# Reordered opening of the first layer: stream order, early loads, modulation columns and the split input projection across all engines

A Trainium2 kernel in raw Bass, reviewed for correctness before it was run.

## The reference

~~~python
import jax
import jax.numpy as jnp
from jax import lax
import numpy as np
D_MODEL = 1024
BATCH = 1
SEQ = 256
DEPTH = 2
GRID_W = 64
CTX_LEN = 256
HEAD_DIM = 64
N_Q_HEADS = 12
N_KV_HEADS = 4
Q_PER_KV = N_Q_HEADS // N_KV_HEADS
ATTN_WIDTH = N_Q_HEADS * HEAD_DIM
KV_WIDTH = N_KV_HEADS * HEAD_DIM
N_FOURIER_GROUPS = 4
FOURIER_GROUP_DIM = 64
FOURIER_WIDTH = N_FOURIER_GROUPS * FOURIER_GROUP_DIM
MIX_WIDTH = ATTN_WIDTH + FOURIER_WIDTH
EVEN_IN_WIDTH = ATTN_WIDTH + 2 * KV_WIDTH + FOURIER_WIDTH
EVEN_SPLITS = (ATTN_WIDTH, ATTN_WIDTH + KV_WIDTH, ATTN_WIDTH + 2 * KV_WIDTH)
CONV_WIDTH = D_MODEL
CONV_K = 3
D_FF = 2816
N_EXPERTS = 8
TOP_K = 2
D_EXPERT = 3584
Q_BLOCK = 128
ROPE_THETA = 10000.0
ROPE_AXIS_DIM = HEAD_DIM // 2
NORM_EPS = 1e-6
N_EVEN = (DEPTH + 1) // 2
N_ODD = DEPTH // 2
kernel_name = 'hybrid_fourier_gqa_shortconv_moe_dit'
def rmsnorm(x, g):
    xf = x.astype(jnp.float32)
    y = xf * lax.rsqrt(jnp.mean(xf * xf, axis=-1, keepdims=True) + NORM_EPS)
    return (y * g.astype(jnp.float32)).astype(x.dtype)
def modulate(x, g, shift, scale):
    return rmsnorm(x, g) * (1 + scale) + shift
def axial_rope_angles(n_tokens):
    rows = n_tokens // GRID_W
    row = jnp.repeat(jnp.arange(rows, dtype=jnp.float32), GRID_W)
    col = jnp.tile(jnp.arange(GRID_W, dtype=jnp.float32), rows)
    half = ROPE_AXIS_DIM // 2
    inv_freq = ROPE_THETA ** (-jnp.arange(half, dtype=jnp.float32) / half)
    return row[:, None] * inv_freq, col[:, None] * inv_freq
def rotate_axis(x, ang):
    cos = jnp.cos(ang)[None, :, None, :]
    sin = jnp.sin(ang)[None, :, None, :]
    x1, x2 = jnp.split(x, 2, axis=-1)
    return jnp.concatenate([x1 * cos - x2 * sin, x1 * sin + x2 * cos], axis=-1)
def rope_2d(x, ang_row, ang_col):
    xf = x.astype(jnp.float32)
    out = jnp.concatenate([rotate_axis(xf[..., :ROPE_AXIS_DIM], ang_row),
                           rotate_axis(xf[..., ROPE_AXIS_DIM:], ang_col)], axis=-1)
    return out.astype(x.dtype)
def heads(t, n):
    return t.reshape(t.shape[0], t.shape[1], n, HEAD_DIM)
def gqa_attend(q, k, v):
    b, lq = q.shape[0], q.shape[1]
    n_blk = lq // Q_BLOCK
    kf = k.astype(jnp.float32)
    qb = q.reshape(b, n_blk, Q_BLOCK, N_KV_HEADS, Q_PER_KV, HEAD_DIM).transpose(1, 0, 2, 3, 4, 5)
    scale = HEAD_DIM ** -0.5
    def one_block(q_blk):
        s = jnp.einsum('bqkgd,bskd->bkgqs', q_blk.astype(jnp.float32), kf) * scale
        p = jax.nn.softmax(s, axis=-1).astype(v.dtype)
        return jnp.einsum('bkgqs,bskd->bqkgd', p, v)
    o = lax.map(one_block, qb)
    return o.transpose(1, 0, 2, 3, 4, 5).reshape(b, lq, ATTN_WIDTH)
def fourier_mix(u):
    b, l = u.shape[0], u.shape[1]
    ug = u.reshape(b, l, N_FOURIER_GROUPS, FOURIER_GROUP_DIM).astype(jnp.float32)
    z = jnp.fft.fft2(ug, axes=(1, 3), norm='ortho')
    return jnp.real(z).reshape(b, l, FOURIER_WIDTH).astype(u.dtype)
def parallel_fourier_gqa(h_lat, h_ctx, w_in, q_gain, k_gain, w_out, ang_row, ang_col, ctx_out):
    q, k, v, f = jnp.split(h_lat @ w_in, EVEN_SPLITS, axis=-1)
    q = rope_2d(rmsnorm(heads(q, N_Q_HEADS), q_gain), ang_row, ang_col)
    k = rope_2d(rmsnorm(heads(k, N_KV_HEADS), k_gain), ang_row, ang_col)
    v = heads(v, N_KV_HEADS)
    if ctx_out:
        q_c, k_c, v_c, f_c = jnp.split(h_ctx @ w_in, EVEN_SPLITS, axis=-1)
        q_c = rmsnorm(heads(q_c, N_Q_HEADS), q_gain)
    else:
        k_c, v_c = jnp.split(h_ctx @ w_in[:, ATTN_WIDTH:ATTN_WIDTH + 2 * KV_WIDTH], 2, axis=-1)
    k_c = rmsnorm(heads(k_c, N_KV_HEADS), k_gain)
    v_c = heads(v_c, N_KV_HEADS)
    attn = gqa_attend(q, jnp.concatenate([k, k_c], axis=1), jnp.concatenate([v, v_c], axis=1))
    y_lat = jnp.concatenate([attn, fourier_mix(f)], axis=-1) @ w_out
    y_ctx = None
    if ctx_out:
        attn_c = gqa_attend(q_c, k_c, v_c)
        y_ctx = jnp.concatenate([attn_c, fourier_mix(f_c)], axis=-1) @ w_out
    return y_lat, y_ctx
def short_conv3(u, w):
    up = jnp.pad(u, ((0, 0), (1, 1), (0, 0)))
    return up[:, :-2] * w[0] + up[:, 1:-1] * w[1] + up[:, 2:] * w[2]
def gated_short_conv(h, w_in, conv_w, w_out):
    b_gate, c_gate, u = jnp.split(h @ w_in, 3, axis=-1)
    return (b_gate * short_conv3(c_gate * u, conv_w)) @ w_out
def swiglu(h, w_gate, w_up, w_down):
    return (jax.nn.silu(h @ w_gate) * (h @ w_up)) @ w_down
def moe_swiglu(h, router, w_gate, w_up, w_down):
    logits = (h @ router).astype(jnp.float32)
    probs = jax.nn.softmax(logits, axis=-1)
    vals, idx = lax.top_k(probs, TOP_K)
    wts = vals / jnp.sum(vals, axis=-1, keepdims=True)
    combine = jnp.sum(jax.nn.one_hot(idx, N_EXPERTS, dtype=jnp.float32) * wts[..., None], axis=-2)
    combine = combine.astype(h.dtype)
    out = jnp.zeros_like(h)
    for e in range(N_EXPERTS):
        out = out + combine[..., e:e + 1] * swiglu(h, w_gate[e], w_up[e], w_down[e])
    return out
def _normal(key, shape, fan_in):
    return jax.random.normal(key, shape, jnp.float32) * (fan_in ** -0.5)
def setup_inputs(seed: int = 0) -> dict:
    key = jax.random.key(seed)
    ks = jax.random.split(key, 21)
    D = D_MODEL
    f32 = jnp.float32
    return {
        'x': jax.random.normal(ks[0], (BATCH, SEQ, D), f32),
        'c': jax.random.normal(ks[1], (BATCH, D), f32),
        'ctx': jax.random.normal(ks[2], (BATCH, CTX_LEN, D), f32),
        'c_ctx': jax.random.normal(ks[3], (D,), f32),
        'ada_w': _normal(ks[4], (DEPTH, D, 6 * D), D),
        'ada_b': 0.02 * jax.random.normal(ks[5], (DEPTH, 6 * D), f32),
        'norm_w': 1.0 + 0.05 * jax.random.normal(ks[6], (DEPTH, 4, D), f32),
        'e_w_in': _normal(ks[7], (N_EVEN, D, EVEN_IN_WIDTH), D),
        'e_q_gain': 1.0 + 0.05 * jax.random.normal(ks[8], (N_EVEN, HEAD_DIM), f32),
        'e_k_gain': 1.0 + 0.05 * jax.random.normal(ks[9], (N_EVEN, HEAD_DIM), f32),
        'e_w_out': _normal(ks[10], (N_EVEN, MIX_WIDTH, D), MIX_WIDTH),
        'e_ffn_gate': _normal(ks[11], (N_EVEN, D, D_FF), D),
        'e_ffn_up': _normal(ks[12], (N_EVEN, D, D_FF), D),
        'e_ffn_down': _normal(ks[13], (N_EVEN, D_FF, D), D_FF),
        'o_w_in': _normal(ks[14], (N_ODD, D, 3 * CONV_WIDTH), D),
        'o_conv_w': _normal(ks[15], (N_ODD, CONV_K, CONV_WIDTH), CONV_K),
        'o_w_out': _normal(ks[16], (N_ODD, CONV_WIDTH, D), CONV_WIDTH),
        'o_router': _normal(ks[17], (N_ODD, D, N_EXPERTS), D),
        'o_exp_gate': _normal(ks[18], (N_ODD, N_EXPERTS, D, D_EXPERT), D),
        'o_exp_up': _normal(ks[19], (N_ODD, N_EXPERTS, D, D_EXPERT), D),
        'o_exp_down': _normal(ks[20], (N_ODD, N_EXPERTS, D_EXPERT, D), D_EXPERT),
    }
def reference(x, c, ctx, c_ctx, ada_w, ada_b, norm_w, e_w_in, e_q_gain, e_k_gain, e_w_out,
              e_ffn_gate, e_ffn_up, e_ffn_down, o_w_in, o_conv_w, o_w_out, o_router,
              o_exp_gate, o_exp_up, o_exp_down):
    ang_row, ang_col = axial_rope_angles(x.shape[1])
    s_c = jax.nn.silu(c)
    s_ctx = jax.nn.silu(c_ctx)
    for i in range(DEPTH):
        even = (i % 2 == 0)
        ctx_out = any(j % 2 == 0 for j in range(i + 1, DEPTH))
        ctx_in = even or ctx_out
        g_pre_mix, g_post_mix, g_pre_ch, g_post_ch = norm_w[i, 0], norm_w[i, 1], norm_w[i, 2], norm_w[i, 3]
        sh1, sc1, gt1, sh2, sc2, gt2 = jnp.split((s_c @ ada_w[i] + ada_b[i])[:, None, :], 6, axis=-1)
        h_lat = modulate(x, g_pre_mix, sh1, sc1)
        h_ctx = None
        if ctx_in:
            csh1, csc1, cgt1, csh2, csc2, cgt2 = jnp.split(s_ctx @ ada_w[i] + ada_b[i], 6, axis=-1)
            h_ctx = modulate(ctx, g_pre_mix, csh1, csc1)
        if even:
            e = i // 2
            y_lat, y_ctx = parallel_fourier_gqa(h_lat, h_ctx, e_w_in[e], e_q_gain[e], e_k_gain[e],
                                                e_w_out[e], ang_row, ang_col, ctx_out)
        else:
            o = i // 2
            y_lat = gated_short_conv(h_lat, o_w_in[o], o_conv_w[o], o_w_out[o])
            y_ctx = gated_short_conv(h_ctx, o_w_in[o], o_conv_w[o], o_w_out[o]) if ctx_out else None
        x = x + gt1 * rmsnorm(y_lat, g_post_mix)
        if ctx_out:
            ctx = ctx + cgt1 * rmsnorm(y_ctx, g_post_mix)
        h_lat = modulate(x, g_pre_ch, sh2, sc2)
        if even:
            y_lat = swiglu(h_lat, e_ffn_gate[e], e_ffn_up[e], e_ffn_down[e])
        else:
            y_lat = moe_swiglu(h_lat, o_router[o], o_exp_gate[o], o_exp_up[o], o_exp_down[o])
        x = x + gt2 * rmsnorm(y_lat, g_post_ch)
        if ctx_out:
            h_ctx = modulate(ctx, g_pre_ch, csh2, csc2)
            if even:
                y_ctx = swiglu(h_ctx, e_ffn_gate[e], e_ffn_up[e], e_ffn_down[e])
            else:
                y_ctx = moe_swiglu(h_ctx, o_router[o], o_exp_gate[o], o_exp_up[o], o_exp_down[o])
            ctx = ctx + cgt2 * rmsnorm(y_ctx, g_post_ch)
    return x
_drawn_inputs = setup_inputs
def setup_inputs(seed=0):
    import zlib
    import numpy as np
    out = dict(_drawn_inputs(seed))
    spreads = {}
    factors = {'e_q_gain': 3.7, 'e_k_gain': 2.891}
    for name, (base, spread) in spreads.items():
        noise = np.random.default_rng([zlib.crc32(name.encode()), seed]).standard_normal(out[name].shape)
        drawn = base * np.exp(spread * noise) if base else spread * noise
        out[name] = jnp.asarray(drawn.astype(out[name].dtype))
    for name, factor in factors.items():
        out[name] = (out[name] * factor).astype(out[name].dtype)
    return out
~~~

## The kernel before

This version passed the check below.

Parts that the change does not touch are left out, as marked.

~~~python
from contextlib import ExitStack
import numpy as np
import concourse.bass as bass
from concourse import mybir
P = 128
D = 1024
KD = D // P
SEQ = 256
TB = SEQ // P
CTX = 256
NKB = (SEQ + CTX) // P
HD = 64
NQ, NKV = 12, 4
PAIRS = NQ // 2
AW, KW, FW = NQ * HD, NKV * HD, 256
FG = 64
GRID_W = 64
D_FF = 2816
NF = D_FF // P
E = 8
DE = 3584
NFE = DE // P
EPS = 1e-6
SCALE = HD ** -0.5
RING = 7
UNIT = 4096
BANK = 512
PART = 256
WIDTHS = (64, 96, 128, 144, 160, 192, 256)
WIDE = 2
TURN_AFTER = 3
BLOCKS = {64: [(0, 64)], 96: [(0, 64), (64, 32)], 128: [(0, 128)], 144: [(0, 128), (128, 32)],
          160: [(0, 128), (128, 32)],
          192: [(0, 128), (128, 64)], 256: [(0, 128), (128, 128)]}
HEAD_ORDER = [h for g in range(2) for i in range(3) for h in (6 * g + i, 6 * g + 3 + i)]
F32 = mybir.dt.float32
I32 = mybir.dt.int32
ALU = mybir.AluOpType
ACT = mybir.ActivationFunctionType
AX = mybir.AxisListType.X
ADA1_FROM = 3
def stream_order():
    order = [("mod", j) for j in range(4)] + [("win", j) for j in range(3)]
    ada0 = [("ada0", s, h) for s in range(4) for h in range(2)]
    ada1 = [("ada1", s, h) for s in range(6) for h in range(2)]
    order += ada0[:6] + [("wout", j) for j in range(2)] + ada0[6:]
    for u in range(NF // 2):
        order.append(("gu", u))
        if u >= ADA1_FROM:
            order += ada1[u - ADA1_FROM:u - ADA1_FROM + 1] if u < ADA1_FROM + 6 else []
    order += [("down", j) for j in range(-(-NF // 4))]
    for j in range(6):
        order += [("owin", j), ada1[6 + j]]
    order += [("owout", j) for j in range(2)]
    return order
ORDER = stream_order()
AT = {what: n for n, what in enumerate(ORDER)}
BASE = len(ORDER)
GU_UNITS = NFE // 2
PER_EXPERT = GU_UNITS + NFE // 4
UNITS = BASE + E * PER_EXPERT
assert PER_EXPERT % RING == 0 and len(WIDTHS) <= 8
LAPS = PER_EXPERT // RING
V_C, V_B0, V_G, V_CONV, V_ROUTER, V_END = 0, 16, 32, 64, 88, 152
C_ID, C_ONE, C_REV, C_PICK, C_ROWS, C_POW, C_EXP, C_TOK, C_END = 0, 128, 256, 264, 266, 270, 278, 286, 288
EMPTY = 65536.0
LAYOUTS = [(0, 64), (0, 128), (64, 32), (128, 32), (128, 64), (128, 128)]
def build(nc, stream, x_in, ctx_in, vecs, consts, rope, dft, gains, ada_b, norm_w, late, out):
    ctx = ExitStack()
    with ctx:
        def sb(name, shape, dt=F32):
            return ctx.enter_context(nc.sbuf_tensor(name, shape, dt))
        def sem(name):
            return ctx.enter_context(nc.semaphore(name))
        ring = sb("ring", [P, RING, UNIT])
        x = sb("x", [P, TB, D])
        hT = sb("hT", [P, KD, SEQ])
        xn = sb("xn", [P, TB, D])
        aT = sb("aT", [P, NFE * SEQ])
        hTe = sb("hTe", [P, KD, SEQ])
        acc = sb("acc", [P, 6 * D])
        gg = sb("gg", [P, 2, D])
        vec = sb("vec", [P, V_END])
        cst = sb("cst", [P, C_END])
        silu_c = sb("silu_c", [P, KD, 2])
        ab = sb("ab", [P, 5, 2, KD])
        mods0 = sb("mods0", [P, 2, KD, 2])
        stat = sb("stat", [P, 128])
        eps = sb("eps", [P, 1])
# ... lines 90 to 93 left out
        rows_store = nc.dram_tensor("rows_store", (SEQ, D), F32).ap()
        slot_table = nc.dram_tensor("slot_table", (SEQ * E, 2), F32).ap()
        ps = ctx.enter_context(nc.psum_tensor("ps", [P, 8, BANK], F32))
# ... lines 97 to 142 left out
        acc_zero, tables_ok, psum_zero, eps_ok = sem("acc_zero"), sem("tables_ok"), sem("psum_zero"), sem("eps_ok")
        silu_ok, mod_sums, mod_ok = sem("silu_ok"), sem("mod_sums"), sem("mod_ok")
        dchain, achain, pchain = sem("dve_chain"), sem("act_chain"), sem("pool_chain")
        root, xn_ok, xT_ok, x_ok = sem("root"), sem("xn_ok"), sem("xT_ok"), sem("x_ok")
        hT_act, hT_dve, raw_act, raw_dve = sem("hT_act"), sem("hT_dve"), sem("raw_act"), sem("raw_dve")
        proj, square, ssum, qk_root = sem("proj"), sem("square"), sem("ssum"), sem("qk_root")
        head_ok, v_ok = sem("head_ok"), sem("v_ok")
        kT_ps, kT_ok, fA_ps, fA_ok, qT_ps, qT_ok, f_ps, f_ok = (
            sem(n) for n in ("kT_ps", "kT_ok", "fA_ps", "fA_ok", "qT_ps", "qT_ok", "f_ps", "f_ok"))
        score, negmax, prob, probT_ps, probT_ok, pv, o_ok = (
            sem(n) for n in ("score", "negmax", "prob", "probT_ps", "probT_ok", "pv", "o_ok"))
        y_ps, kz_zero, norm_p, mod_rows, mod_part_ok = (
            sem(n) for n in ("y_ps", "kz_zero", "norm_p", "mod_rows", "mod_part_ok"))
        red_ps, red_ok, rows_ok, ada_acc = sem("red_ps"), sem("red_ok"), sem("rows_ok"), sem("ada_acc")
        gu_ps, silu_out, a_ok = sem("gu_ps"), sem("silu_out"), sem("a_ok")
# ... lines 158 to 167 left out
        stored = sem("stored")
        def slot(what):
            return ring[:, AT[what] % RING, :]
        def wait_landed(eng, what):
            n = AT[what]
            eng.wait_ge(landed[n % RING], 16 * (n // RING + 1))
        def used_up(ins, what):
            ins.then_inc(used[AT[what] % RING], 1)
        def pre_stat(norm, b):
            c = 4 * (TB * norm + b)
            return stat[:, c:c + 1], stat[:, c + 1:c + 2], stat[:, c + 2:c + 3]
        def post_stat(norm, b):
            c = 40 + 3 * (TB * norm + b)
            return stat[:, c:c + 1], stat[:, c + 1:c + 2], stat[:, c + 2:c + 3]
        HEADS = [4, 4, 4, 4, 8, 8, 4, 4]
        hstat = sb("hstat", [P, 3, 40])
        att = sb("att", [P, 3, TB * NQ])
        rt = sb("rt", [P, 8, TB])
        def hcols(i, blk):
            c = sum(HEADS[:blk])
            return hstat[:, i, c:c + HEADS[blk]]
        def y_bank(b):
            return ps[:, 4 + 2 * b:6 + 2 * b, :]
        block = ctx.enter_context(nc.Block())
        @block.sync
        def _(sp):
            sp.dma_start(vec[:, :], vecs).then_inc(small_in, 16)
            sp.dma_start(cst[:, :], consts).then_inc(small_in, 16)
            sp.dma_start(x[:, :, :], x_in.rearrange("(b p) d -> p b d", p=P)).then_inc(x_in_s, 16)
            sp.dma_start(ctx_x, ctx_in.rearrange("(b p) d -> p b d", p=P)).then_inc(ctx_in_s, 16)
            for s in range(RING):
                sp.dma_start(ring[:, s, :], stream[s, :, :]).then_inc(landed[s], 16)
            with sp.Fori(1, UNITS // RING) as lap:
                for s in range(RING):
                    sp.wait_ge(used[s], lap)
                    sp.dma_start(ring[:, s, :], stream[lap * RING + s, :, :]).then_inc(landed[s], 16)
            for s in range(UNITS % RING):
                sp.wait_ge(used[s], UNITS // RING)
                sp.dma_start(ring[:, s, :], stream[UNITS - UNITS % RING + s, :, :]).then_inc(landed[s], 16)
        @block.gpsimd
        def _(pool):
            pool.memset(acc[:, 0:4096], 0.0).then_inc(pchain, 1)
            pool.dma_start(dftL, dft[:, 0:1024].rearrange("p (b n) -> p b n", b=TB)).then_inc(tables_in, 16)
            pool.dma_start(dftD, dft[:, 1024:1280].rearrange("p (b n) -> p b n", b=2)).then_inc(tables_in, 16)
            pool.dma_start(rope_t.rearrange("p w c b n -> p (w c b n)"), rope).then_inc(tables_in, 16)
            pool.dma_start(gain_t.rearrange("p w c n -> p (w c n)"), gains.to_broadcast([P, 256])).then_inc(tables_in, 16)
            pool.wait_ge(pchain, 1)
            pool.dma_start(acc[0:1, 0:4096], ada_b[0:1, 2048:6144]).then_inc(bias_in, 16)
            for i in range(2):
                pool.dma_start(gg[:, i, :], norm_w[2 * i + 1:2 * i + 2, :].to_broadcast([P, D])).then_inc(rows_in, 16)
            pool.wait_ge(proj, 4)
            pool.memset(kz, 0.0).then_inc(kz_zero, 1)
            pool.wait_ge(red_ps, 6)
            pool.wait_ge(score, TB * NQ)
            pool.wait_ge(f_ps, 1)
            pool.memset(acc[:, :], 0.0).then_inc(pchain, 1)
            pool.wait_ge(pchain, 2)
            pool.dma_start(acc[0:1, :], ada_b[1:2, :]).then_inc(bias_in, 16)
            pool.wait_ge(head_ok, 8)
            pool.memset(empties, EMPTY).then_inc(pchain, 1)
            pool.wait_ge(pchain, 3)
            pool.dma_start(slot_table.rearrange("(p r) w -> p (r w)", p=P), empties).then_inc(table_empty, 16)
            pool.wait_ge(x_ok, 2 * TB)
            for i in range(2):
                pool.dma_start(gg[:, i, :], norm_w[4 + 2 * i + 1:4 + 2 * i + 2, :].to_broadcast([P, D])).then_inc(rows_in, 16)
            pool.wait_ge(red_ps, 13)
            pool.dma_start(acc[:, 5632:6016], late).then_inc(late_in, 16)
            pool.wait_ge(xn_ok, 5 * TB)
            pool.dma_start(rows_store.rearrange("(b p) d -> p b d", p=P), xn[:, :, :]).then_inc(rows_out_s, 16)
            pool.wait_ge(table_empty, 16)
# ... lines 238 to 267 left out
            for o in (0, 2, 3, 4):
                load_list(o)
            for e in range(2, E):
                fetch_rows(e)
        @block.scalar
        def _(act):
            links = [0]
            def link(ins):
                links[0] += 1
                ins.then_inc(achain, 1)
                act.wait_ge(achain, links[0])
            def rms(src, junk, st, n):
                link(act.activation(junk, src, ACT.Square, accum_out=st[0]))
                act.activation(st[1], st[0], ACT.Sqrt, bias=eps[:, 0:1], scale=1.0 / n).then_inc(root, 1)
            act.wait_ge(small_in, 32)
            act.activation(silu_c[:, :, :], vec[:, V_C:V_C + 2 * KD].rearrange("p (k v) -> p k v", v=2),
                           ACT.Silu).then_inc(silu_ok, 1)
            act.wait_ge(eps_ok, 1)
            act.wait_ge(x_in_s, 16)
            for b in range(TB):
                rms(x[:, b, :], xn[:, b, :], pre_stat(0, b), D)
            act.wait_ge(ctx_in_s, 16)
            for b in range(TB):
                rms(ctx_x[:, b, :], acc[:, 4096 + D * b:4096 + D * (b + 1)], pre_stat(1, b), D)
            act.wait_ge(xT_ok, TB)
            for j in range(4):
                act.activation(hT[:, 2 * j:2 * j + 2, :].rearrange("p k t -> p (k t)"), ps[:, j, :],
                               ACT.Copy).then_inc(raw_act, 1)
            for j in range(4):
                act.wait_ge(mod_rows, j + 1)
                act.activation(mod_part[:, j, :], ps[:, j, :], ACT.Copy).then_inc(mod_part_ok, 1)
            act.wait_ge(mod_ok, 1)
            act.wait_ge(raw_dve, 4)
            for k in range(KD):
                act.activation(hTc[:, k, :], hTc[:, k, :], ACT.Identity, bias=ab[:, 1, 1, k:k + 1],
                               scale=ab[:, 1, 0, k:k + 1]).then_inc(hT_act, 1)
            for blk in range(8):
                nh = HEADS[blk]
                act.wait_ge(proj, blk + 1)
                if blk < NKB:
                    dst = k_tok[:, blk, :]
                else:
                    dst = q_tok[:, blk % 2, (0 if blk < 6 else 512):(512 if blk < 6 else 768)]
                act.activation(dst, ps[:, blk, 0:nh * HD], ACT.Square).then_inc(square, 1)
                if blk < NKB:
                    act.activation(v_tok[:, blk, :], ps[:, blk, 256:512], ACT.Copy).then_inc(v_ok, 1)
                elif blk >= 6:
                    act.activation(f_tok[:, blk % 2, :], ps[:, blk, 256:512], ACT.Copy).then_inc(v_ok, 1)
                act.wait_ge(ssum, blk + 1)
                act.activation(hcols(1, blk), hcols(0, blk), ACT.Sqrt, bias=eps[:, 0:1],
                               scale=1.0 / HD).then_inc(qk_root, 1)
            act.wait_ge(kz_zero, 1)
            act.wait_ge(kT_ps, 2)
            for j in range(2):
                for a in range(2):
                    rows = slice(a * HD, (a + 1) * HD)
                    act.activation(kz[rows, 2 * j + a, :], ps[rows, j, :], ACT.Copy).then_inc(kT_ok, 1)
            act.wait_ge(qT_ps, 1)
            for j in range(3):
                act.activation(qT[:, 2 * j:2 * j + 2, :].rearrange("p k t -> p (k t)"), ps[:, 4 + j, :],
                               ACT.Copy).then_inc(qT_ok, 1)
            for n in range(TB * NQ + 3):
                m = n - 3
                if m >= 0:
                    act.wait_ge(probT_ps, m + 1)
                    if m >= 4:
                        act.wait_ge(pv, (m - 4) // 2 + 1)
                    act.activation(probsT[:, m % 4, :], ps[:, 4 + m % 2, :], ACT.Copy).then_inc(probT_ok, 1)
                if n < TB * NQ:
                    act.wait_ge(negmax, n + 1)
                    if n >= 4:
                        act.wait_ge(probT_ps, n - 3)
                    act.activation(probs[:, n % 4, :], ps[:, n % 4, :], ACT.Exp, bias=att[:, 0, n:n + 1],
                                   accum_out=att[:, 1, n:n + 1]).then_inc(prob, 1)
                if n == 2:
                    act.wait_ge(f_ps, 1)
                    act.activation(mixT[:, 6:8, :].rearrange("p k t -> p (k t)"), ps[:, 7, :],
                                   ACT.Copy).then_inc(f_ok, 1)
            def post_pre(post, pre):
                for b in range(TB):
                    act.wait_ge(y_ps, TB * post + b + 1)
                    rms(y_bank(b).rearrange("p a n -> p (a n)"), xn[:, b, :], post_stat(post, b), D)
                    act.wait_ge(x_ok, TB * post + b + 1)
                    rms(x[:, b, :], xn[:, b, :], pre_stat(pre, b), D)
                    act.wait_ge(xT_ok, TB * pre + b + 1)
                    for k in range(KD // 2):
                        act.activation(hT[:, k, b * P:(b + 1) * P], ps[:, 4 + 2 * b, k * P:(k + 1) * P],
                                       ACT.Identity, bias=ab[:, pre, 1, k:k + 1],
                                       scale=ab[:, pre, 0, k:k + 1]).then_inc(hT_act, 1)
            post_pre(0, 2)
            for j in range(NF):
# ... lines 359 to 361 left out
            for j in range(KD):
                act.wait_ge(conv_ps, j + 1)
                if j >= 2:
                    act.wait_ge(z_ok, j - 1)
                act.activation(conv_c[:, j % 2, :], ps[:, 2 * (j % 2), SEQ:2 * SEQ], ACT.Copy).then_inc(c_out, 1)
            post_pre(2, 4)
            act.wait_ge(exp_in, 1)
            act.activation(rt[:, 4, :], rt[:, 3, :], ACT.Exp).then_inc(exp_out, 1)
            def take_gather(count):
                for k in range(KD // 2):
                    if k % 2 == 0:
                        act.wait_ge(gather_ps, count + k // 2 + 1)
                    act.activation(hTe[:, k, :], ps[:, k // 2, (k % 2) * SEQ:(k % 2 + 1) * SEQ], ACT.Identity,
                                   bias=ab[:, 4, 1, k:k + 1], scale=ab[:, 4, 0, k:k + 1]).then_inc(hTe_act, 1)
            take_gather(0)
            act.wait_ge(width_ok, 1)
# ... lines 378 to 380 left out
            with act.Fori(0, E) as e:
                act.reg_alu(which, widths, 7, ALU.bitwise_and)
                act.reg_alu(widths, widths, 3, ALU.logical_shift_right)
                def take_turned(u):
                    act.wait_ge(eT_ps, e * GU_UNITS + u + 1)
                    act.activation(aT_e[:, u, :, :].rearrange("p b n -> p (b n)"), ps[:, 6 + u % 2, :],
                                   ACT.Copy).then_inc(eT_ok, 1)
                def silu_units(wide):
                    for u in range(GU_UNITS):
                        act.wait_ge(e_ps, e * GU_UNITS + u + 1)
                        q = 2 * (u % 2)
                        act.activation(gated_e[:, u % 2, :, :], ps[:, q:q + 2, 0:SEQ], ACT.Silu).then_inc(e_silu, 1)
                        if u and not wide:
                            take_turned(u - 1)
                    if wide:
# ... lines 396 to 404 left out
                for b in (1, 0):
                    act.wait_ge(ye_ps, e * 4 + 4 - 2 * b)
                    act.activation(y_slot[:, b, 0:BANK], ps[:, 4 + 2 * b, :], ACT.Copy).then_inc(ye_act, 1)
            act.activation(stat[:, 127:128], eps[:, 0:1], ACT.Sqrt)
            for b in range(TB):
                act.wait_ge(comb_ok, 4 * E + 2 * b + 2)
                rms(y_sum[:, b, :], xn[:, b, :], post_stat(3, b), D)
            for b in range(TB):
                act.wait_ge(x_ok, 3 * TB + b + 1)
                act.dma_start(out[b * P:(b + 1) * P, :], x[:, b, :]).then_inc(stored, 16)
            act.wait_ge(stored, 16 * TB)
        @block.vector
        def _(dve):
            links = [0]
            def link(ins):
                links[0] += 1
                ins.then_inc(dchain, 1)
                dve.wait_ge(dchain, links[0])
            dve.memset(eps[:, :], EPS).then_inc(eps_ok, 1)
            dve.memset(ps[:, :, :], 0.0).then_inc(psum_zero, 1)
            roots = [0]
            def norm_rows(src, dst, st):
                roots[0] += 1
                dve.wait_ge(root, roots[0])
                link(dve.reciprocal(st[2], st[1]))
                dve.tensor_scalar(dst, src, st[2], None, ALU.mult).then_inc(xn_ok, 1)
            dve.wait_ge(x_in_s, 16)
            for b in range(TB):
                norm_rows(x[:, b, :], xn[:, b, :], pre_stat(0, b))
            dve.wait_ge(ctx_in_s, 16)
            for b in range(TB):
                norm_rows(ctx_x[:, b, :], ctx_x[:, b, :], pre_stat(1, b))
            dve.wait_ge(xT_ok, 2 * TB)
            for j in range(4):
                dve.tensor_copy(hTc[:, 2 * j:2 * j + 2, :].rearrange("p k t -> p (k t)"),
                                ps[:, 4 + j, :]).then_inc(raw_dve, 1)
            dve.wait_ge(small_in, 32)
            dve.wait_ge(mod_sums, 1)
            b0 = vec[:, V_B0:V_B0 + 16]
            link(dve.tensor_tensor(mods0[:, :, :, :].rearrange("p s k v -> p (s k) v"),
                                   ps[:, 4, 0:32].rearrange("p (m v) -> p m v", v=2),
                                   b0.unsqueeze(2).to_broadcast([P, 16, 2]), ALU.add))
            for v in range(2):
                dve.tensor_copy(ab[:, v, 1, :], mods0[:, 0, :, v])
                last = dve.scalar_tensor_tensor(out=ab[:, v, 0, :], in0=mods0[:, 1, :, v], scalar=1.0,
                                                in1=vec[:, V_G:V_G + KD], op0=ALU.add, op1=ALU.mult)
            last.then_inc(mod_ok, 1)
            dve.wait_ge(mod_ok, 1)
            dve.wait_ge(raw_act, 4)
            for k in range(KD):
                dve.tensor_scalar(hT[:, k, :], hT[:, k, :], ab[:, 0, 0, k:k + 1], ab[:, 0, 1, k:k + 1],
                                  ALU.mult, ALU.add).then_inc(hT_dve, 1)
            def ada_unit(layer, s, h, parts=range(4), cols=slice(0, D)):
                what = (f"ada{layer}", s, h)
                if parts[0] == 0 and cols.start == 0:
                    if s == 0 and h == 0:
                        dve.wait_ge(bias_in, 16 * (layer + 1))
                    wait_landed(dve, what)
                dst = acc[:, s * D:(s + 1) * D][:, cols]
                for k in parts:
                    last = dve.scalar_tensor_tensor(out=dst, in0=slot(what)[:, k * D:(k + 1) * D][:, cols],
                                                    scalar=silu_c[:, 4 * h + k, 0:1], in1=dst,
                                                    op0=ALU.mult, op1=ALU.add)
                    if k < 3 or cols.stop < D:
                        link(last)
                if parts[-1] < 3 or cols.stop < D:
                    return
                used_up(last, what)
                n = AT[what]
                dve.wait_ge(used[n % RING], n // RING + 1)
                dve.sem_inc(ada_acc, 1)
            def head_block(blk):
                nh = HEADS[blk]
# ... lines 478 to 483 left out
                dve.wait_ge(square, blk + 1)
                dve.tensor_reduce(hcols(0, blk), heads, AX, ALU.add).then_inc(ssum, 1)
                dve.wait_ge(qk_root, blk + 1)
                link(dve.reciprocal(hcols(2, blk), hcols(1, blk)))
                link(dve.tensor_tensor(heads, ps[:, blk, 0:nh * HD].rearrange("p (h d) -> p h d", d=HD),
                                       hcols(2, blk).unsqueeze(2).to_broadcast([P, nh, HD]), ALU.mult))
                if 2 <= blk < NKB:
                    dve.tensor_tensor(heads, heads, gain_t[:, 1, 0:1, :].to_broadcast([P, nh, HD]),
                                      ALU.mult).then_inc(head_ok, 1)
                    return
                b = blk % 2
                dve.tensor_tensor(roped[:, 0:nh * HD].rearrange("p (h d) -> p h d", d=HD), heads,
                                  rope_t[:, w, 0, b:b + 1, :].to_broadcast([P, nh, HD]), ALU.mult)
                for a in range(2):
                    part = dst.rearrange("p (h x a d) -> p h x a d", x=2, a=2, d=16)[:, :, :, 1 - a, :]
                    to = rotated[:, 0:nh * HD].rearrange("p (h x a d) -> p h x a d", x=2, a=2, d=16)[:, :, :, a, :]
                    tab = rope_t[:, w, 1, b, :].rearrange("p (x a d) -> p x a d", x=2, a=2)[:, :, a, :]
                    last = dve.tensor_tensor(to, part, tab.unsqueeze(1).to_broadcast([P, nh, 2, 16]), ALU.mult)
                link(last)
                dve.tensor_tensor(dst, roped[:, 0:nh * HD], rotated[:, 0:nh * HD], ALU.add).then_inc(head_ok, 1)
                dve.wait_ge(head_ok, blk + 1)
            dve.wait_ge(tables_in, 64)
            for w in range(2):
                for c in range(2):
# ... lines 508 to 537 left out
            def gate_half(i, bank):
                half = gg[:, i // 2, (i % 2) * BANK:(i % 2 + 1) * BANK]
                dve.tensor_tensor(half, half, ps[:, bank, :], ALU.mult).then_inc(red_ok, 1)
            def rows_out(bank):
                dve.tensor_copy(red_rows, ps[:, bank, :]).then_inc(rows_ok, 1)
# ... lines 543 to 560 left out
            def post_pre(post, pre):
                for b in range(TB):
# ... lines 563 to 566 left out
                    link(dve.scalar_tensor_tensor(out=xn[:, b, :], in0=y_bank(b).rearrange("p a n -> p (a n)"),
                                                  scalar=st[2], in1=gg[:, post % 2, :], op0=ALU.mult, op1=ALU.mult))
                    dve.tensor_tensor(x[:, b, :], x[:, b, :], xn[:, b, :], ALU.add).then_inc(x_ok, 1)
                    norm_rows(x[:, b, :], xn[:, b, :], pre_stat(pre, b))
                    dve.wait_ge(xT_ok, TB * pre + b + 1)
                    for k in range(KD // 2, KD):
                        dve.tensor_scalar(hT[:, k, b * P:(b + 1) * P], ps[:, 5 + 2 * b, (k % 4) * P:(k % 4 + 1) * P],
                                          ab[:, pre, 0, k:k + 1], ab[:, pre, 1, k:k + 1], ALU.mult,
                                          ALU.add).then_inc(hT_dve, 1)
            post_pre(0, 2)
            units1 = [(s, h) for s in range(6) for h in range(2)]
# ... lines 578 to 633 left out
            top(tmp8, second, 1)
            dve.tensor_tensor(chosen, first, second, ALU.add).then_inc(chosen_ok, 1)
            dve.tensor_tensor(rt[:, 3, :], rt[:, 1, :], rt[:, 0, :], ALU.subtract).then_inc(exp_in, 1)
            dve.wait_ge(rank_ps, 1)
# ... lines 638 to 651 left out
            def take_gather(count):
                for k in range(KD // 2, KD):
                    if k % 2 == 0:
                        dve.wait_ge(gather_ps, count + k // 2 + 1)
                    dve.tensor_scalar(hTe[:, k, :], ps[:, k // 2, (k % 2) * SEQ:(k % 2 + 1) * SEQ],
                                      ab[:, 4, 0, k:k + 1], ab[:, 4, 1, k:k + 1], ALU.mult,
                                      ALU.add).then_inc(hTe_dve, 1)
            dve.wait_ge(exp_out, 1)
            link(dve.tensor_scalar(rt[:, 5, :], rt[:, 4, :], 1.0, None, ALU.add))
# ... lines 661 to 679 left out
            def weigh(e):
# ... lines 681 to 686 left out
                dve.reg_alu(wide, which, WIDE, ALU.is_lt)
                dve.reg_alu(list1, list1, wide, ALU.add)
                dve.reg_alu(list1, list1, E, ALU.mult)
                dve.reg_alu(list0, list0, e, ALU.add)
                dve.reg_alu(list1, list1, e, ALU.add)
                dve.wait_ge(lists_in, 16 * sum(P // n for _, n in LAYOUTS))
                for b, r in enumerate((list0, list1)):
# ... lines 694 to 697 left out
            with dve.Fori(0, E) as e:
# ... lines 699 to 710 left out
                for i in range(4):
                    dve.wait_ge(comb_ps, e * 4 + i + 1)
                    part = y_sum[:, i // 2, (i % 2) * BANK:(i % 2 + 1) * BANK]
                    dve.tensor_tensor(part, part, ps[:, 4 + i, :], ALU.add).then_inc(comb_ok, 1)
            for b in range(TB):
                st = post_stat(3, b)
                roots[0] += 1
                dve.wait_ge(root, roots[0])
                link(dve.reciprocal(st[2], st[1]))
                link(dve.scalar_tensor_tensor(out=xn[:, b, :], in0=y_sum[:, b, :], scalar=st[2],
                                              in1=gg[:, 1, :], op0=ALU.mult, op1=ALU.mult))
                dve.tensor_tensor(x[:, b, :], x[:, b, :], xn[:, b, :], ALU.add).then_inc(x_ok, 1)
        @block.tensor
        def _(pe):
            def turn_rows(src, bank0, order):
                for b in range(TB):
                    pe.wait_ge(xn_ok, order * TB + b + 1)
                    for k in range(KD):
                        last = pe.transpose(ps[:, bank0 + k // 2, (k % 2) * SEQ + b * P:(k % 2) * SEQ + (b + 1) * P],
                                            src[:, b, k * P:(k + 1) * P], ident)
                    last.then_inc(xT_ok, 1)
            pe.wait_ge(small_in, 32)
            pe.wait_ge(psum_zero, 1)
            turn_rows(xn, 0, 0)
            turn_rows(ctx_x, 4, 1)
            pe.wait_ge(silu_ok, 1)
            pe.wait_ge(raw_act, 4)
            pe.wait_ge(raw_dve, 1)
            def mod_columns(j):
                pe.wait_ge(mod_part_ok, j + 1)
                for m in range(4):
                    c = 2 * (4 * j + m)
                    last = pe.matmul(ps[:, 4, c:c + 2], mod_part[:, j, m * P:(m + 1) * P], pick,
                                     start=True, stop=True)
                return last
            for j in range(4):
                wait_landed(pe, ("mod", j))
                w = slot(("mod", j)).rearrange("p (k n) -> p k n", k=KD)
                for half in range(2):
                    for r in range(4):
                        last = pe.matmul(ps[32 * r:32 * r + 2, j, :], silu_c[:, 2 * r + half, :],
                                         w[:, 2 * r + half, :], start=(half == 0), stop=(half == 1))
                last.then_inc(mod_rows, 1)
                if j:
                    used_up(mod_columns(j - 1), ("mod", j - 1))
            mod_columns(3).then_inc(mod_sums, 1)
            for blk in range(8):
                unit = ("win", 0 if blk < 4 else 1 if blk < 6 else 2)
                lhs = hTc if blk in (2, 3) else hT
                b = blk % 2
                wait_landed(pe, unit)
                w = slot(unit).rearrange("p (k n) -> p k n", k=KD)
                if blk == 0:
                    pe.wait_ge(mod_part_ok, 4)
                if blk == 4:
                    pe.wait_ge(raw_dve, 4)
                for k in range(KD):
                    if blk == 0:
                        pe.wait_ge(hT_dve, k + 1)
                    if blk == 2:
                        pe.wait_ge(hT_act, k + 1)
                    last = pe.matmul(ps[:, blk, :], lhs[:, k, b * P:(b + 1) * P], w[:, k, :],
                                     start=(k == 0), stop=(k == KD - 1))
                    if k == 0 and blk in (0, 4, 6):
                        used_up(last, {0: ("mod", 3), 4: ("win", 0), 6: ("win", 1)}[blk])
                last.then_inc(proj, 1)
            pe.wait_ge(head_ok, 4)
            pe.wait_ge(v_ok, 4)
            for j in range(2):
                for b in range(NKB):
                    last = pe.transpose(ps[:, j, b * P:(b + 1) * P], k_tok[:, b, j * P:(j + 1) * P], ident)
                    if j == 0 and b == 0:
                        used_up(last, ("win", 2))
                last.then_inc(kT_ps, 1)
            pe.wait_ge(v_ok, 6)
            pe.wait_ge(tables_in, 64)
            for j in range(2):
                for b in range(TB):
                    last = pe.matmul(ps[:, 2 + j, :], f_tok[:, b, j * P:(j + 1) * P], dftL[:, b, :],
                                     start=(b == 0), stop=(b == TB - 1))
            last.then_inc(fA_ps, 1)
            pe.wait_ge(head_ok, 8)
            for i in range(PAIRS):
                for b in range(TB):
                    last = pe.transpose(ps[:, 4 + i // 2, (i % 2) * SEQ + b * P:(i % 2) * SEQ + (b + 1) * P],
                                        q_tok[:, b, i * P:(i + 1) * P], ident)
            last.then_inc(qT_ps, 1)
# ... lines 798 to 800 left out
            for n in range(TB * NQ + 5):
# ... lines 802 to 807 left out
                if n == 2:
                    for j in range(2):
                        for c in range(2):
                            last = pe.matmul(ps[:, 7, j * SEQ:(j + 1) * SEQ], dftD[:, c, :],
                                             fA[j][:, c * SEQ:(c + 1) * SEQ], start=(c == 0), stop=(c == 1))
                    last.then_inc(f_ps, 1)
# ... lines 814 to 822 left out
                m = n - 5
                if m >= 0 and m % 2:
                    i, b = m // 4, (m // 2) % 2
                    pe.wait_ge(probT_ok, m + 1)
# ... lines 827 to 839 left out
            for i in range(2):
                pe.matmul(ps[:, i, :], ones, acc[:, i * BANK:(i + 1) * BANK], start=True, stop=True).then_inc(red_ps, 1)
            def sum_rows(c, bank, before=None):
                for r in range(4):
# ... lines 844 to 862 left out
            def wait_hT(pre, b, k):
                half = KD // 2
                pe.wait_ge(hT_act if k < half else hT_dve, KD + KD * (pre - 2) + half * b + k % half + 1)
            def project(units, per_unit, nblocks, lhs, pre, inserted, lhs_ok=None):
                for b in range(TB):
                    for k in range(nblocks):
                        unit = units[k // per_unit]
                        if b == 0 and k % per_unit == 0:
                            wait_landed(pe, unit)
                        w = slot(unit).rearrange("p (k n) -> p k n", k=per_unit)
                        if (b, k) in inserted:
                            inserted[b, k]()
                        if b == 0 and lhs_ok is not None:
                            pe.wait_ge(lhs_ok, k + 1)
                        if b == 1 and k == nblocks - 2:
                            turn(pre, 0)
# ... lines 879 to 914 left out
            for j in range(4, NF):
# ... lines 916 to 919 left out
                if j == 5:
                    pe.wait_ge(ada_acc, 8)
                    for i in range(2):
                        c = 3 * D + i * BANK
                        pe.matmul(ps[:, 4 + i, :], ones, acc[:, c:c + BANK], start=True, stop=True).then_inc(red_ps, 1)
            pe.wait_ge(ada_acc, 8 + 4)
            sum_rows(0, 7, ("gu", NF // 2 - 1))
# ... lines 927 to 968 left out
            def gates_conv():
                pe.wait_ge(z_ok, KD)
                for i in range(4):
                    c = (5 if i >= 2 else 2) * D + (i % 2) * BANK
                    pe.matmul(ps[:, i, :], ones, acc[:, c:c + BANK], start=True, stop=True).then_inc(red_ps, 1)
            def columns_conv():
                pe.wait_ge(rows_ok, 3)
# ... lines 976 to 1160 left out
def kernel(**inputs):
# ... lines 1162 to 1214 left out
    consts = np.concatenate([np.eye(P), np.ones((P, P)), np.tile(E - np.arange(E), (P, 1)),
                             np.arange(P)[:, None] % 32 == np.arange(2),
                             np.arange(P)[:, None] == 32 * np.arange(4),
                             np.tile(8.0 ** np.arange(E), (P, 1)), np.tile(np.arange(E), (P, 1)),
                             np.arange(P)[:, None] + P * np.arange(TB)], axis=1).astype(f32)
    late = np.concatenate([np.tile(np.arange(SEQ), (P, 1)), np.triu(np.ones((P, P)), 1)], axis=1).astype(f32)
# ... lines 1221 to 1241 left out
    args = [nc.dram_tensor(k, v.shape, F32, kind="ExternalInput").ap() for k, v in arrays.items()]
    out = nc.dram_tensor("out", (SEQ, D), F32, kind="ExternalOutput").ap()
# ... lines 1244 to 1247 left out
~~~

## The change

The change aims to start the input projection sooner, by bringing in only what the first half of the contraction needs. The stream now delivers `mod 0`, `mod 2` and `win 0` first, so shift and scale for channel blocks 0 to 3 are ready early; the context rows and the Fourier tables load later. The modulation sums move to PSUM banks 4 to 6. This lets projection blocks 0 and 1 accumulate their first half in banks 0 and 1 while the context rows are still being normed and turned, and blocks 0 to 3 finish with the second half once `mod 1` and `mod 3` arrive.

~~~diff
--- before.py
+++ after.py
@@ -39,9 +39,9 @@
 ACT = mybir.ActivationFunctionType
 AX = mybir.AxisListType.X
 ADA1_FROM = 3
 def stream_order():
-    order = [("mod", j) for j in range(4)] + [("win", j) for j in range(3)]
+    order = [("mod", 0), ("mod", 2), ("win", 0), ("mod", 1), ("mod", 3), ("win", 1), ("win", 2)]
     ada0 = [("ada0", s, h) for s in range(4) for h in range(2)]
     ada1 = [("ada1", s, h) for s in range(6) for h in range(2)]
     order += ada0[:6] + [("wout", j) for j in range(2)] + ada0[6:]
     for u in range(NF // 2):
@@ -193,10 +193,11 @@
         def _(sp):
             sp.dma_start(vec[:, :], vecs).then_inc(small_in, 16)
             sp.dma_start(cst[:, :], consts).then_inc(small_in, 16)
             sp.dma_start(x[:, :, :], x_in.rearrange("(b p) d -> p b d", p=P)).then_inc(x_in_s, 16)
-            sp.dma_start(ctx_x, ctx_in.rearrange("(b p) d -> p b d", p=P)).then_inc(ctx_in_s, 16)
             for s in range(RING):
+                if s == AT["mod", 1]:
+                    sp.dma_start(ctx_x, ctx_in.rearrange("(b p) d -> p b d", p=P)).then_inc(ctx_in_s, 16)
                 sp.dma_start(ring[:, s, :], stream[s, :, :]).then_inc(landed[s], 16)
             with sp.Fori(1, UNITS // RING) as lap:
                 for s in range(RING):
                     sp.wait_ge(used[s], lap)
@@ -206,14 +207,16 @@
                 sp.dma_start(ring[:, s, :], stream[UNITS - UNITS % RING + s, :, :]).then_inc(landed[s], 16)
         @block.gpsimd
         def _(pool):
             pool.memset(acc[:, 0:4096], 0.0).then_inc(pchain, 1)
-            pool.dma_start(dftL, dft[:, 0:1024].rearrange("p (b n) -> p b n", b=TB)).then_inc(tables_in, 16)
-            pool.dma_start(dftD, dft[:, 1024:1280].rearrange("p (b n) -> p b n", b=2)).then_inc(tables_in, 16)
+            wait_landed(pool, ("mod", 2))
             pool.dma_start(rope_t.rearrange("p w c b n -> p (w c b n)"), rope).then_inc(tables_in, 16)
             pool.dma_start(gain_t.rearrange("p w c n -> p (w c n)"), gains.to_broadcast([P, 256])).then_inc(tables_in, 16)
             pool.wait_ge(pchain, 1)
             pool.dma_start(acc[0:1, 0:4096], ada_b[0:1, 2048:6144]).then_inc(bias_in, 16)
+            wait_landed(pool, ("mod", 3))
+            pool.dma_start(dftL, dft[:, 0:1024].rearrange("p (b n) -> p b n", b=TB)).then_inc(tables_in, 16)
+            pool.dma_start(dftD, dft[:, 1024:1280].rearrange("p (b n) -> p b n", b=2)).then_inc(tables_in, 16)
             for i in range(2):
                 pool.dma_start(gg[:, i, :], norm_w[2 * i + 1:2 * i + 2, :].to_broadcast([P, D])).then_inc(rows_in, 16)
             pool.wait_ge(proj, 4)
             pool.memset(kz, 0.0).then_inc(kz_zero, 1)
@@ -285,23 +288,30 @@
             act.wait_ge(eps_ok, 1)
             act.wait_ge(x_in_s, 16)
             for b in range(TB):
                 rms(x[:, b, :], xn[:, b, :], pre_stat(0, b), D)
-            act.wait_ge(ctx_in_s, 16)
-            for b in range(TB):
-                rms(ctx_x[:, b, :], acc[:, 4096 + D * b:4096 + D * (b + 1)], pre_stat(1, b), D)
             act.wait_ge(xT_ok, TB)
             for j in range(4):
                 act.activation(hT[:, 2 * j:2 * j + 2, :].rearrange("p k t -> p (k t)"), ps[:, j, :],
                                ACT.Copy).then_inc(raw_act, 1)
-            for j in range(4):
-                act.wait_ge(mod_rows, j + 1)
-                act.activation(mod_part[:, j, :], ps[:, j, :], ACT.Copy).then_inc(mod_part_ok, 1)
-            act.wait_ge(mod_ok, 1)
+            def take_mod(n):
+                act.wait_ge(mod_rows, n + 1)
+                act.activation(mod_part[:, n, :], ps[:, 4 + n % 2, :], ACT.Copy).then_inc(mod_part_ok, 1)
+            def shift_scale_ctx(h):
+                act.wait_ge(mod_ok, h + 1)
+                for k in range(KD // 2 * h, KD // 2 * (h + 1)):
+                    act.activation(hTc[:, k, :], hTc[:, k, :], ACT.Identity, bias=ab[:, 1, 1, k:k + 1],
+                                   scale=ab[:, 1, 0, k:k + 1]).then_inc(hT_act, 1)
+            take_mod(0)
+            take_mod(1)
+            act.wait_ge(ctx_in_s, 16)
+            for b in range(TB):
+                rms(ctx_x[:, b, :], acc[:, 4096 + D * b:4096 + D * (b + 1)], pre_stat(1, b), D)
+            take_mod(2)
             act.wait_ge(raw_dve, 4)
-            for k in range(KD):
-                act.activation(hTc[:, k, :], hTc[:, k, :], ACT.Identity, bias=ab[:, 1, 1, k:k + 1],
-                               scale=ab[:, 1, 0, k:k + 1]).then_inc(hT_act, 1)
+            shift_scale_ctx(0)
+            take_mod(3)
+            shift_scale_ctx(1)
             for blk in range(8):
                 nh = HEADS[blk]
                 act.wait_ge(proj, blk + 1)
                 if blk < NKB:
@@ -430,31 +440,35 @@
                 dve.tensor_scalar(dst, src, st[2], None, ALU.mult).then_inc(xn_ok, 1)
             dve.wait_ge(x_in_s, 16)
             for b in range(TB):
                 norm_rows(x[:, b, :], xn[:, b, :], pre_stat(0, b))
+            dve.wait_ge(small_in, 32)
+            def shift_scale(h):
+                ks = slice(KD // 2 * h, KD // 2 * (h + 1))
+                dve.wait_ge(mod_sums, h + 1)
+                b0 = vec[:, V_B0:V_B0 + 16].rearrange("p (s k) -> p s k", s=2)[:, :, ks]
+                link(dve.tensor_tensor(mods0[:, :, ks, :], ps[:, 6, 0:32].rearrange("p (s k v) -> p s k v", s=2, v=2)[:, :, ks, :],
+                                       b0.unsqueeze(3).to_broadcast([P, 2, KD // 2, 2]), ALU.add))
+                for v in range(2):
+                    dve.tensor_copy(ab[:, v, 1, ks], mods0[:, 0, ks, v])
+                    last = dve.scalar_tensor_tensor(out=ab[:, v, 0, ks], in0=mods0[:, 1, ks, v], scalar=1.0,
+                                                    in1=vec[:, V_G + ks.start:V_G + ks.stop], op0=ALU.add, op1=ALU.mult)
+                    if v == 0:
+                        link(last)
+                        dve.wait_ge(raw_act, 4)
+                        for k in range(ks.start, ks.stop):
+                            dve.tensor_scalar(hT[:, k, :], hT[:, k, :], ab[:, 0, 0, k:k + 1], ab[:, 0, 1, k:k + 1],
+                                              ALU.mult, ALU.add).then_inc(hT_dve, 1)
+                last.then_inc(mod_ok, 1)
+            shift_scale(0)
             dve.wait_ge(ctx_in_s, 16)
             for b in range(TB):
                 norm_rows(ctx_x[:, b, :], ctx_x[:, b, :], pre_stat(1, b))
             dve.wait_ge(xT_ok, 2 * TB)
             for j in range(4):
                 dve.tensor_copy(hTc[:, 2 * j:2 * j + 2, :].rearrange("p k t -> p (k t)"),
                                 ps[:, 4 + j, :]).then_inc(raw_dve, 1)
-            dve.wait_ge(small_in, 32)
-            dve.wait_ge(mod_sums, 1)
-            b0 = vec[:, V_B0:V_B0 + 16]
-            link(dve.tensor_tensor(mods0[:, :, :, :].rearrange("p s k v -> p (s k) v"),
-                                   ps[:, 4, 0:32].rearrange("p (m v) -> p m v", v=2),
-                                   b0.unsqueeze(2).to_broadcast([P, 16, 2]), ALU.add))
-            for v in range(2):
-                dve.tensor_copy(ab[:, v, 1, :], mods0[:, 0, :, v])
-                last = dve.scalar_tensor_tensor(out=ab[:, v, 0, :], in0=mods0[:, 1, :, v], scalar=1.0,
-                                                in1=vec[:, V_G:V_G + KD], op0=ALU.add, op1=ALU.mult)
-            last.then_inc(mod_ok, 1)
-            dve.wait_ge(mod_ok, 1)
-            dve.wait_ge(raw_act, 4)
-            for k in range(KD):
-                dve.tensor_scalar(hT[:, k, :], hT[:, k, :], ab[:, 0, 0, k:k + 1], ab[:, 0, 1, k:k + 1],
-                                  ALU.mult, ALU.add).then_inc(hT_dve, 1)
+            shift_scale(1)
             def ada_unit(layer, s, h, parts=range(4), cols=slice(0, D)):
                 what = (f"ada{layer}", s, h)
                 if parts[0] == 0 and cols.start == 0:
                     if s == 0 and h == 0:
@@ -731,50 +745,69 @@
                     last.then_inc(xT_ok, 1)
             pe.wait_ge(small_in, 32)
             pe.wait_ge(psum_zero, 1)
             turn_rows(xn, 0, 0)
-            turn_rows(ctx_x, 4, 1)
-            pe.wait_ge(silu_ok, 1)
-            pe.wait_ge(raw_act, 4)
-            pe.wait_ge(raw_dve, 1)
-            def mod_columns(j):
-                pe.wait_ge(mod_part_ok, j + 1)
+            def mod_products(n):
+                what = ("mod", (0, 2, 1, 3)[n])
+                wait_landed(pe, what)
+                w = slot(what).rearrange("p (k n) -> p k n", k=KD)
+                for half in range(2):
+                    for r in range(4):
+                        last = pe.matmul(ps[32 * r:32 * r + 2, 4 + n % 2, :], silu_c[:, 2 * r + half, :],
+                                         w[:, 2 * r + half, :], start=(half == 0), stop=(half == 1))
+                last.then_inc(mod_rows, 1)
+            def mod_columns(n):
+                pe.wait_ge(mod_part_ok, n + 1)
+                j = (0, 2, 1, 3)[n]
                 for m in range(4):
                     c = 2 * (4 * j + m)
-                    last = pe.matmul(ps[:, 4, c:c + 2], mod_part[:, j, m * P:(m + 1) * P], pick,
+                    last = pe.matmul(ps[:, 6, c:c + 2], mod_part[:, n, m * P:(m + 1) * P], pick,
                                      start=True, stop=True)
+                    if m == 0:
+                        used_up(last, ("mod", j))
                 return last
-            for j in range(4):
-                wait_landed(pe, ("mod", j))
-                w = slot(("mod", j)).rearrange("p (k n) -> p k n", k=KD)
-                for half in range(2):
-                    for r in range(4):
-                        last = pe.matmul(ps[32 * r:32 * r + 2, j, :], silu_c[:, 2 * r + half, :],
-                                         w[:, 2 * r + half, :], start=(half == 0), stop=(half == 1))
-                last.then_inc(mod_rows, 1)
-                if j:
-                    used_up(mod_columns(j - 1), ("mod", j - 1))
-            mod_columns(3).then_inc(mod_sums, 1)
-            for blk in range(8):
+            def project_in(blk, ks):
                 unit = ("win", 0 if blk < 4 else 1 if blk < 6 else 2)
-                lhs = hTc if blk in (2, 3) else hT
+                lhs, lhs_ok = (hTc, hT_act) if blk in (2, 3) else (hT, hT_dve)
                 b = blk % 2
-                wait_landed(pe, unit)
                 w = slot(unit).rearrange("p (k n) -> p k n", k=KD)
-                if blk == 0:
-                    pe.wait_ge(mod_part_ok, 4)
-                if blk == 4:
-                    pe.wait_ge(raw_dve, 4)
-                for k in range(KD):
-                    if blk == 0:
-                        pe.wait_ge(hT_dve, k + 1)
-                    if blk == 2:
-                        pe.wait_ge(hT_act, k + 1)
+                for k in ks:
+                    if blk in (0, 2):
+                        pe.wait_ge(lhs_ok, k + 1)
                     last = pe.matmul(ps[:, blk, :], lhs[:, k, b * P:(b + 1) * P], w[:, k, :],
                                      start=(k == 0), stop=(k == KD - 1))
-                    if k == 0 and blk in (0, 4, 6):
-                        used_up(last, {0: ("mod", 3), 4: ("win", 0), 6: ("win", 1)}[blk])
-                last.then_inc(proj, 1)
+                    if k == 0 and blk in (4, 6):
+                        used_up(last, {4: ("win", 0), 6: ("win", 1)}[blk])
+                return last
+            halves = range(KD // 2), range(KD // 2, KD)
+            pe.wait_ge(silu_ok, 1)
+            mod_products(0)
+            mod_columns(0)
+            mod_products(1)
+            mod_columns(1).then_inc(mod_sums, 1)
+            wait_landed(pe, ("win", 0))
+            pe.wait_ge(raw_act, 4)
+            for blk in range(2):
+                project_in(blk, halves[0])
+            pe.wait_ge(mod_ok, 1)
+            turn_rows(ctx_x, 4, 1)
+            pe.wait_ge(raw_dve, 1)
+            mod_products(2)
+            pe.wait_ge(raw_dve, 2)
+            mod_products(3)
+            project_in(2, halves[0])
+            pe.wait_ge(raw_dve, 3)
+            mod_columns(2)
+            mod_columns(3).then_inc(mod_sums, 1)
+            project_in(3, halves[0])
+            for blk in range(4):
+                project_in(blk, halves[1]).then_inc(proj, 1)
+            pe.wait_ge(raw_dve, 4)
+            pe.wait_ge(mod_ok, 2)
+            for blk in range(4, 8):
+                if blk % 2 == 0:
+                    wait_landed(pe, ("win", blk // 2 - 1))
+                project_in(blk, range(KD)).then_inc(proj, 1)
             pe.wait_ge(head_ok, 4)
             pe.wait_ge(v_ok, 4)
             for j in range(2):
                 for b in range(NKB):
~~~

## The check

The check is the build for the chip, then a run in the instruction-level simulator with its race detector on. The run must end, and the outputs must be finite and agree with the reference within bounds. The ways it can end:

A. it passes
B. a data race: two accesses to the same memory (SBUF, PSUM or DRAM) that nothing orders, a PSUM bank conflict among them
C. a semaphore race: a wait that different increments can meet, or an increment or clear that is not ordered with a wait and can change what the wait sees
D. deadlock or hang: instructions wait on each other for ever, whether the build finds the cycle, the simulator stops, or the run times out
E. NaN or inf turns up in an output or on the way
F. wrong values: finite, but they differ from the reference by more than the check allows
G. a read of memory that was never written or still holds another tile's data, or an access out of bounds
H. the build refuses the kernel: no space, an operand or instruction that the hardware rules do not allow, or a check of the builder such as low-precision accumulation
I. the chip stops the program with an error

## The review, before the run

**PSUM banks 4 to 7, the riskiest visible part.**
- `mod_products(0)` and `mod_products(1)` write banks 4 and 5 after `psum_zero`. ScalarE reads them in `take_mod`, and `mod_columns(n)` waits `mod_part_ok, n + 1`. Both banks are therefore drained before `turn_rows(ctx_x, 4, 1)` overwrites them.
- Bank 6 holds the first sums. VectorE reads them in `shift_scale(0)`, and `pe.wait_ge(mod_ok, 1)` stands before the context transposes.
- The transposes are copied out in order. `raw_dve` 1, 2 and 3 guard `mod_products(2)` in bank 4, `mod_products(3)` in bank 5 and `mod_columns(2)` in bank 6.
- Before blocks 4 to 7, `raw_dve` 4 frees bank 7, `mod_ok` 2 frees bank 6, and `mod_part_ok` 3 and 4 have freed banks 4 and 5.

**Open accumulation groups.** Blocks 0 to 3 start at k=0 and stop at k=7, with other matmuls in between. Those matmuls touch only banks 4 to 7 or another block's own bank. The Trainium skill's PSUM page says a starting matmul clears bits only within its own bank and quadrants, so the half sums survive. `raw_act` 4 is awaited before bank 0 is reused.

**Columns.** `mod 0` and `mod 2` write columns 0–7 and 16–23. `shift_scale(0)` reads `s*16 + 2k + v` for k 0–3, which is the same set. The second pair gives 8–15 and 24–31. `mod_part` is indexed by n on both sides, and the column by j.

**Stale rows.** `take_mod` copies all 128 partitions, but the products write only two rows per quadrant. The other rows hold memset zeros or finite transposes, and `pick` multiplies them by zero. No NaN enters.

**Counts.**
- `hT_dve` and `hT_act` reach 4 after the first half and 8 after the second. Blocks 0 and 2 wait `k + 1`; blocks 1 and 3 follow them in program order. The later `wait_hT` base of `KD` still holds.
- `mod_rows` and `mod_part_ok` reach 4; `mod_sums` and `mod_ok` reach 2.
- The order of `root` and `xn_ok` is unchanged: two latent blocks, then two context blocks.
- `tables_in` still totals 64, and both visible waits ask for 64.

**Deadlock.**
- ScalarE runs `take_mod(0)`, `take_mod(1)`, the context norms, `take_mod(2)`, half 0 of the context modulation, `take_mod(3)`, then half 1.
- TensorE runs `mod_products(3)` before it waits on `hT_act`, so `take_mod(3)` has its input. `mod_columns(3)` then feeds `shift_scale(1)`. There is no cycle.
- GpSimd's new waits depend only on loads the sync engine issues without waiting.

**Ring.**
- The slots are now mod0=0, mod2=1, win0=2, mod1=3, mod3=4, win1=5, win2=6, and each is released once.
- The release on the m=0 column matmul follows every read of that weight slot.
- Slot 2 is freed only at block 4, which delays its adaLN unit and the loads that the sync engine issues after it. Blocks 4 to 7 wait for no `head_ok`, so VectorE's head and adaLN work cannot block that release.
- The GpSimd wait `landed >= 16` is met by the first load alone; the second load of a slot starts only after `used`.

**Same-engine hazards.** `link` follows the `mods0` write and the v=0 `ab` write before VectorE uses them. The v=1 half reaches ScalarE through `mod_ok`.

**Shapes.** The new 4-D add has three free dims, as `head_block` already uses. Only one of its inputs is in PSUM.

**Least trust: storage that is not shown.** The views `mod_part`, `ctx_x` and `hTc` are defined in omitted lines.
- Two lifetimes newly overlap. `mod_part` 0 and 1 are now live while `ctx_x` is loaded and normed, and they precede the junk writes to `acc[:, 4096 + D * b:...]`.
- If `mod_part` shares bytes with `ctx_x` or that tail of `acc`, nothing orders the accesses and the detector would report a race.
- A home in `xn` would be safe, because `mod_rows` follows the transposes of `xn`. So would the later head buffers, which are written after `proj`.
- The host packing of `stream` is also hidden. It must follow `ORDER`, which the other interleaved units already make likely.

Chances: A 74%, B 14%, C 3%, D 3%, E 1%, F 3%, G 1%, H 1%, I 0%.

Forecast: A.

## The result

The version passed the check. It also gave the right result on a Trainium2 chip.

## Which parts matter

Each of these was run through the same check:

- the change without its part at lines 197 to 211 (from `sp.dma_start(ctx_x, ctx_in.rearrange("(b p) d -> p b d", p=P)).then_in`) of the kernel before: failed with a data race ("RaceCondition: Single-core race (core 0) / WRITE(aT) without proper synchronization with prior op WRITE(aT) that updates tables_in to 16, but this WRITE only waited on tables_in >= 0. Both are SDMA packets (numbered per (queue, engine) ring, over the whole run, in the order their producers registered them): prior is packets on SWDGE queue 0 (qPoolDynamic) engines 0,1,2,3,4,5,6,7,8,9,10,11,12,13,14,15 (#0 on engine 0); current is packets on SWDGE queue 0 (qPoolDynamic) engines 0,1,2,3,4,5,6,7,8,9,10,11,12,13,14,15 (#5 on engine 0): same ring (engine 0), b")
- the change without its part at lines 289 to 303 (from `act.wait_ge(ctx_in_s, 16)`) of the kernel before: read memory that it had not written, or went out of bounds ("RuntimeError: Attempt to read data for sbuf tensor ab (id: 17) accessed memory that's uninitialized")
- the change without its part at lines 441 to 776 (from `dve.wait_ge(small_in, 32)`) of the kernel before: deadlocked ("DeadlockException: Deadlock detected! / simulate(): machine quiescent with 50 timeline(s) still parked — deadlock: /   core 0 I-150: parked on SemWait { wait: SyncWait { sync_type: semaphore, id: 139, ant_name: Some("proj"), wait_mode: sem_ge_imm, wait_value: Some(4), wait_reg: None }, receive_overhead_ns: 35 }")

## Why

The pass rests on the points below.

**Producers of the first half precede the context work on every engine.**
- VectorE runs `shift_scale(0)` before the context `norm_rows`, and ScalarE runs `take_mod(0)` and `take_mod(1)` before the context `rms`. TensorE must therefore run `mod_products(0)` to `mod_columns(1)` before `turn_rows(ctx_x, 4, 1)`, and it does.
- The run without lines 441 to 776 puts the old TensorE order back, together with VectorE's old modulation lines from `dve.wait_ge(small_in, 32)` on. There, `turn_rows(ctx_x, 4, 1)` stands before every modulation product and waits for `xn_ok` 3.
- That count needs ScalarE's context `rms`. In ScalarE's order it stands after `take_mod(0)`, which waits for `mod_rows` 1.
- `mod_rows` comes from TensorE products placed after that turn, so the two engines wait for each other.
- Of the 50 parked timelines, the message as printed names only a wait for `proj` 4. By the code this is GpSimd's `pool.wait_ge(proj, 4)`, a bystander; the cycle is read from the code.

**Half counts.**
- `mod_ok` now rises twice, and `shift_scale_ctx(h)` waits `mod_ok, h + 1`.
- With ScalarE's old part, one wait for `mod_ok` 1 stood before all eight channel blocks. At that count only blocks 0 to 3 of `ab[:, 1]` are written.
- The run stopped on an unwritten read of `ab`. Block 4 is the first that fits, though the message gives no column. That old part also copied `mod_part` from banks 0 to 3, a second fault, which stands earlier in ScalarE's order and which the message does not report.

**Banks 4 to 7.**
- `mod_columns(n)` waits `mod_part_ok, n + 1`, so banks 4 and 5 are drained before the context transposes.
- `pe.wait_ge(raw_dve, 1)` and `pe.wait_ge(raw_dve, 2)` alone let banks 4 and 5 be overwritten. Without one of them, products could land on transposes VectorE is still copying (not run).
- Other waits have a second cover in the code. `xn_ok` 3 follows VectorE's bank 6 read, besides `mod_ok` 1.
- `project_in(2, halves[0])` needs `hT_act`, which follows ScalarE's wait for `raw_dve` 4, so bank 6 is free even without `raw_dve` 3. Dropping these waits was not run.

**Open sums in banks 0 to 3.**
- Between the halves, TensorE writes only banks 4 to 7 or another block's bank. The Trainium skill's PSUM page says a starting matmul clears bits only in its own bank and written quadrants.
- Starting again at k = 4 would drop half the contraction (not run).
- `pe.wait_ge(raw_act, 4)` precedes the first projection matmul in bank 0.

**Loads.**
- The run without lines 197 to 211 restored the early `dftL` and `dftD` loads but kept the later ones. In issue order GpSimd's first six loads are `dftL`, `dftD`, rope, gains, bias, `dftL`, which matches packets #0 and #5.
- The race is therefore the same table written twice. It shows that both halves of the move belong together. It does not show that the new `wait_landed` calls are needed.
- The context load is issued once because `AT["mod", 1]` is 3, below `RING`. An index of 7 or more would never issue it, and the waits on `ctx_in_s` would hang (not run).

**Not settled.**
- The storage of `mod_part`, `ctx_x` and `hTc` is not visible. The pass shows that no race was found, not where they lie.
- No run isolates the stream order, a single wait, or the speed gained.

## On a chip

The version did give the right result on a Trainium2 chip, so that run answers the question of values. The PSUM page of the Trainium skill says two engines in one bank and quadrant at once raise an error and can corrupt data; the printed waits order every such pair found by reading. Whether the new order is faster rests on nothing shown.

## The review in hindsight

The forecast of A was right. The deciding step was the bank-by-bank walk of PSUM 4 to 7, with "`raw_dve` 1, 2 and 3 guard `mod_products(2)` in bank 4, `mod_products(3)` in bank 5 and `mod_columns(2)` in bank 6", together with the counts of `hT_dve`, `hT_act`, `mod_sums` and `mod_ok` by half. The run with ScalarE's part left out broke at the doubled `mod_ok` count.

There is one real gap. The deadlock paragraph starts from ScalarE's sequence and says "There is no cycle". It does not trace what the first half needs: VectorE and ScalarE now hold back the context norms until TensorE has done the first modulation products. That exchange is the one that locked up when lines 441 to 776, with TensorE's new order, were left out. The conclusion was still correct, since the printed TensorE order puts `mod_products(0)` before `turn_rows(ctx_x, 4, 1)`.

The 14% on a race concerned storage in lines left out above, and the review marked it as such.

## What to carry to other kernels

When work is reordered across engines that hand results to each other, lay the new orders side by side and check that each producer stands before the step its consumer now holds back; putting TensorE's old order back, with some of VectorE's old lines, deadlocked here. When a step is split into halves, check that every waiter of the old single count now waits for its own half, since one left at 1 read unwritten memory. When a load is moved, check that the old issue is gone, and trace a hang past the reported waiter, which may only be a bystander.
